# A change to a kernel

A Trainium2 kernel in raw Bass. Each change is traced through the code before it is run; then its result is given, and at the end why.

## The inputs

From the reference program:

~~~python
D_MODEL = 1024
BATCH = 1
SEQ = 512
DEPTH = 2
N_MEM = 256
NORM_EPS = 1e-6
NEG_INF = -1e30
ATTN_BLOCK = 128
LRU_WIDTH = 1024
LRU_BLOCKS = 16
LRU_BLOCK_DIM = LRU_WIDTH // LRU_BLOCKS
CONV_WIDTH = 4
LRU_C = 8.0
LRU_A_MIN = 0.9
LRU_A_MAX = 0.999
DIL_GROUPS = ((128, 1), (512, 4), (2048, 16))
DIL_HEADS = 4
DIL_HEAD_DIM = 128
DIL_WIDTH = DIL_HEADS * DIL_HEAD_DIM
DIL_QKV = len(DIL_GROUPS) * DIL_WIDTH
MEM_HEADS = 4
MEM_HEAD_DIM = 64
MEM_WIDTH = MEM_HEADS * MEM_HEAD_DIM
NSA_HEADS = 16
NSA_KV_GROUPS = 2
NSA_HEADS_PER_GROUP = NSA_HEADS // NSA_KV_GROUPS
NSA_HEAD_DIM = 64
NSA_WIDTH = NSA_HEADS * NSA_HEAD_DIM
NSA_KV = NSA_KV_GROUPS * NSA_HEAD_DIM
CMP_BLOCK = 32
CMP_STRIDE = 16
SLC_BLOCK = 64
SLC_TOP_N = 8
WIN_SIZE = 512
PHI_HIDDEN = 256
SEL_FORCE = 1e6
N_EVEN = (DEPTH + 1) // 2
N_ODD = DEPTH // 2
HAWK_IN_SPLITS = (LRU_WIDTH, LRU_WIDTH, DIL_QKV, DIL_QKV, DIL_QKV, DIL_WIDTH, MEM_WIDTH, MEM_WIDTH)
HAWK_IN = sum(HAWK_IN_SPLITS)
MEM_LEN = 256
def setup_inputs(seed=0):
    out = dict(first_inputs(seed))
    for name, value in second_inputs(seed + 1).items():
        if name != "x":
            out[name + "_2"] = value
    return out
def setup_inputs(seed=0):
    import zlib
    import numpy as np
    out = dict(_drawn_inputs(seed))
    spreads = {}
    factors = {'hawk_norm': 5.693,
     'hawk_gate_a_b': 8.0,
     'hawk_gate_x_b': 8.0,
     'hawk_mem_norm': 8.0,
     'nsa_norm': 7.273,
     'nsa_pe_k': 8.0,
     'nsa_pe_v': 2.949,
     'nsa_mem_norm': 8.0,
     'mem_2': 3.609,
     'lambda_q1_2': 4.649,
     'lambda_k1_2': 4.924,
     'lambda_q2_2': 8.0,
     'lambda_k2_2': 6.804,
     'diff_subln_g_2': 38.924,
     'w_mem_kv_2': 3.529,
     'w_br_mem_2': 3.528,
     'router_bias_2': 6.895}
    for name, (base, spread) in spreads.items():
        noise = np.random.default_rng([zlib.crc32(name.encode()), seed]).standard_normal(out[name].shape)
        drawn = base * np.exp(spread * noise) if base else spread * noise
        out[name] = __import__('jax').numpy.asarray(drawn.astype(out[name].dtype))
    for name, factor in factors.items():
        out[name] = (out[name] * factor).astype(out[name].dtype)
    return out
~~~

## The kernel

This version passes the check below. Parts that the changes do not touch are left out, as marked.

~~~python
import itertools
from collections import namedtuple
from contextlib import ExitStack, contextmanager
import concourse.bass as bass
import numpy as np
from concourse import mybir
F32 = mybir.dt.float32
F32R = mybir.dt.float32r
I32 = mybir.dt.int32
ALU = mybir.AluOpType
ACT = mybir.ActivationFunctionType
AX_X = mybir.AxisListType.X
P = 128
BANK = 512
SEQ = 512
TT = SEQ // P
D = 1024
DK = D // P
N_MEM = 256
MT = N_MEM // P
BIG = 1e30
LRU = 1024
CONV_W = 4
HAWK_COLS = dict(xa=0, za=1024, q=2048, k=3584, v=5120, zb=6656, qm=7168, zm=7424)
DIL_GROUPS, DIL_HEADS, DIL_HD = 3, 4, 128
# ... lines 26 to 29 left out
NSA_HEADS, NSA_GROUPS, NSA_HD = 16, 2, 64
# ... lines 31 to 33 left out
NSA_OUT = 1280
# ... lines 35 to 38 left out
N_EXPERTS, N_EGROUPS, PER_GROUP, D_FF = 16, 4, 4, 512
# ... lines 40 to 52 left out
    ps = ident = columns = w_slots = col = fetched = n_fetched = expert_fetched = router_loaded = None
@contextmanager
def stage(nc, *names):
    sems, every, number = {}, [], next(stages)
    for name in names:
        base, _, n = name.partition("*")
# ... lines 59 to 67 left out
def Tensors(nc):
    with ExitStack() as stack:
        def make(name, shape, dtype=F32):
            t = stack.enter_context(nc.sbuf_tensor(f"{name}_{next(tensors_made)}", shape, dtype))
            places[t.name] = (nc, nc.sbuf_base - 4 * int(np.prod(shape[1:])))
            return t
        yield make
# ... lines 75 to 88 left out
def as_r(ap):
    t = ap.tensor
    if t.name not in rounded_views:
        nc, offset = places[t.name]
        rounded_views[t.name] = nc.alloc_sbuf_tensor_at(f"{t.name}_r", list(t.shape), F32R, offset=offset)
    return bass.AP(rounded_views[t.name], ap.offset, ap.ap)
# ... lines 95 to 97 left out
    return bag(hi=sb(f"{name}_hi", [P, k, n]), lo=sb(f"{name}_lo", [P, k, n]))
def three_passes(pe, out, left, right, start, stop):
    pe.matmul(out, as_r(left[1]), as_r(right[0]), start=start, stop=False)
    pe.matmul(out, as_r(left[0]), as_r(right[1]), start=False, stop=False)
    return pe.matmul(out, as_r(left[0]), as_r(right[0]), start=False, stop=stop)
def split(dve, hi, lo, rounded, at, done):
    dve.tensor_copy(as_r(hi), lo).then_inc(rounded, 1)
    dve.wait_ge(rounded, at)
    dve.tensor_tensor(as_r(lo), lo, as_r(hi).bitcast(F32), ALU.subtract).then_inc(done, 1)
def weight_part(m, slot):
    w = m.w_slots[slot]
    return w[:, 0:4, :], w[:, 4:8, :]
def rows_of(w, k0, ks, col, n):
    return w[k0 * P:(k0 + ks) * P, col:col + n].rearrange("(k p) n -> p k n", p=P)
def fetch_ahead(nc, m, pieces):
    with stage(nc) as (block, s):
        @block.sync
        def _(sp):
            for slot, src in enumerate(pieces):
                sp.dma_start(weight_part(m, slot)[1][:, 0:src.shape[1], 0:src.shape[2]], src).then_inc(m.fetched, 16)
    m.n_fetched += len(pieces)
def take_fetched(sp, m, loaded):
    sp.wait_ge(m.fetched, 16 * m.n_fetched)
    sp.sem_inc(loaded, 16)
def job_pieces(job):
    return [rows_of(job["w"], 4 * slot, 4, job["col"], job["width"]) for slot in range(2)]
def projection(nc, m, xT, jobs, ahead=False, beside=None, angles=None, rider=None):
    ps = m.ps
    Chunk = namedtuple("Chunk", "job c per tile low turn wn read")
    plan, tiles, lows, turns, weighted, read = [], 0, 0, 0, 0, 0
    rider = rider or bag(names=(), dve={}, act={}, act_first=None, pool=None, sync=None)
    def tiles_of(job):
        if job["kind"] in "MG":
            return len(job["parts"])
        return job["width"] // P if job["kind"] == "T" else job.get("ntok", SEQ) // P
# ... lines 133 to 135 left out
    for job in jobs:
        for c in range(job["chunks"]):
            per = tiles_of(job)
            plan.append(Chunk(job, c, per, tiles, lows, turns, weighted, read))
            tiles += per
            if job["kind"] != "G":
                weighted, read = weighted + 1, tiles
            turns += per if job.get("turn") else 0
            lows += sum(has_low(job, j) for j in range(per))
    def bank_of(n, j):
        job = plan[n].job
# ... lines 147 to 153 stand in the diff
        kind, col, w, first_col, toks_of = job["kind"], j * P, job["width"], 0, [j]
        if kind == "M":
# ... lines 156 to 162 stand in the diff
                    cols = slice(col, col + P)
                    mm = three_passes(pe, ps[:, bank:bank + ntok], (hi[:, k, cols], lo[:, k, cols]),
                                      (x.hi[:, row, 0:ntok], x.lo[:, row, 0:ntok]), row == 0, row == DK - 1)
                else:
                    toks, cols = slice(t * P, (t + 1) * P), slice(first_col, first_col + w)
                    mm = three_passes(pe, ps[:, bank + at * w:bank + (at + 1) * w], (x.hi[:, row, toks], x.lo[:, row, toks]),
# ... lines 169 to 175 stand in the diff
            for n, (job, c, per, tile, low, turn, wn, read) in enumerate(plan):
                if job["kind"] == "G":
                    continue
                w = job["width"]
                for slot in range(2):
                    if ahead and n == 0:
                        take_fetched(sp, m, s.weights_loaded[slot])
                        continue
                    if wn and slot == 0:
                        sp.wait_ge(s.slot_read, wn)
                    elif wn:
                        sp.wait_ge(s.tile_ready, read)
                    sp.dma_start(weight_part(m, slot)[1][:, :, 0:w], rows_of(job["w"], 4 * slot, 4, job["col"] + c * w, w)).then_inc(
                        s.weights_loaded[slot], 16)
                if n == 0 and rider.sync:
                    rider.sync(sp, s)
        @block.vector
        def _(dve):
            def take_low(n):
                job, c, per, tile, low, turn, wn, read = plan[n]
                for j in range(per):
                    if has_low(job, j):
                        dve.wait_ge(s.tile_taken, tile + j + 1)
                        low_of = job["low"][j] if job["kind"] == "M" else job["low"]
                        low_of(dve, bank_of(n, j), c, j).then_inc(s.tile_split, 1)
            def take_turned(n):
                job, c, per, tile, low, turn, wn, read = plan[n]
# ... lines 203 to 205 left out
                for j in range(per):
# ... lines 207 to 214 left out
                    if j:
                        low_of_turned(raw, hi, scale, c, j - 1, turn)
                low_of_turned(raw, hi, scale, c, per - 1, turn)
            def low_of_turned(raw, hi, scale, c, j, turn):
# ... lines 219 to 224 stand in the diff
                if beside and n >= beside[0]:
                    dve.wait_ge(s.tile_taken, plan[n - 1].tile)
# ... lines 227 to 238 stand in the diff
                        next(work, None)
                        next(work, None)
                if n:
                    take_turned(n - 1)
            take_low(len(plan) - 1)
            for _ in work:
                pass
            if "last" in rider.dve:
                rider.dve["last"](dve, s)
        @block.tensor
        def _(pe):
            for n, (job, c, per, tile, low, turn, wn, read) in enumerate(plan):
                if n >= 2:
                    pe.wait_ge(s.tile_taken, plan[n - 1].tile)
                    if plan[n - 1].low:
                        pe.wait_ge(s.tile_split, plan[n - 1].low)
                    if plan[n - 1].turn:
                        pe.wait_ge(s.crossed, plan[n - 1].turn)
                if job["kind"] == "G":
                    job["ready"](pe, s)
# ... lines 259 to 266 stand in the diff
                        for i in range(before.per):
                            pe.wait_ge(s.tile_taken, before.tile + i + 1)
                            pe.matmul(bank_of(n - 1, i), m.late.rotate[:, :], before.job["turn"].raw[:, 4 * before.c + i, :],
                                      start=True, stop=True).then_inc(s.rotated, 1)
                mm.then_inc(s.slot_read, 1)
                pe.wait_ge(s.weights_split[1], 2 * wn + 2)
                for j in range(per):
                    products(pe, n, j, 1).then_inc(s.tile_ready, 1)
        @block.scalar
        def _(act):
            def take_turned(n):
                job, c, per, tile, low, turn, wn, read = plan[n]
                if job.get("turn"):
                    for j in range(per):
# ... lines 281 to 286 stand in the diff
                if n:
                    take_turned(n - 1)
                if job["kind"] == "G":
                    job["before"](act, s)
                for j in range(per):
                    act.wait_ge(s.tile_ready, tile + j + 1)
                    job["take"](act, bank_of(n, j), c, j).then_inc(s.tile_taken, 1)
                if n in rider.act:
                    rider.act[n](act, s)
        @block.gpsimd
        def _(pool):
            for n, (job, c, per, tile, low, turn, wn, read) in enumerate(plan):
                if job.get("turn"):
                    for j in range(per):
                        raw = job["turn"].raw[:, 4 * c + j, :]
                        pool.wait_ge(s.rotated, turn + j + 1)
                        pool.tensor_tensor(raw, raw, angles.cos, ALU.mult).then_inc(s.straight, 1)
            if rider.pool:
                rider.pool(pool, s)
def take_T(dst, func=ACT.Copy, first=0, per=4, scale=1.0):
    return lambda act, bank, c, j: act.activation(dst[:, per * c + (first + j), :], bank, func, scale=scale)
def take_N(dst, func=ACT.Copy, width=512):
    return lambda act, bank, c, j: act.activation(
        dst[:, j, c * width:(c + 1) * width], bank, func)
# ... lines 311 to 315 left out
def to_columns(nc, m, src, tiles, dst, gain=None, pair=None):
    n = src.shape[2] // P
    width = tiles * P
    with stage(nc, "turned", "taken", "split") as (block, s):
        @block.tensor
        def _(pe):
            for k in range(n):
                if k >= 8:
                    pe.wait_ge(s.split if pair else s.taken, k - 7)
                for t in range(tiles):
                    mm = pe.transpose(m.ps[:, (k % 8) * BANK + t * P:(k % 8) * BANK + (t + 1) * P],
                                      src[:, t, k * P:(k + 1) * P], m.ident[:, :])
                mm.then_inc(s.turned, 1)
        @block.scalar
        def _(act):
            for k in range(n):
                act.wait_ge(s.turned, k + 1)
                bank = m.ps[:, (k % 8) * BANK:(k % 8) * BANK + width]
                to = as_r(pair.hi[:, k, 0:width]) if pair else dst[k][:, 0:width]
                scale = 1.0 if gain is None else gain[:, k:k + 1]
                act.activation(to, bank, ACT.Copy, scale=scale).then_inc(s.taken, 1)
        if pair:
            @block.vector
            def _(dve):
                for k in range(n):
                    dve.wait_ge(s.taken, k + 1)
                    bank = m.ps[:, (k % 8) * BANK:(k % 8) * BANK + width]
                    dve.scalar_tensor_tensor(out=as_r(pair.lo[:, k, 0:width]), in0=bank,
                                             scalar=1.0 if gain is None else gain[:, k:k + 1],
                                             in1=as_r(pair.hi[:, k, 0:width]).bitcast(F32), op0=ALU.mult, op1=ALU.subtract).then_inc(s.split, 1)
# ... lines 346 to 352 left out
def layer_norm_rows(nc, m, x, gain, shift, fetch=None):
    with Tensors(nc) as sb, stage(nc, "row_loaded", "totalled", "averaged", "centred", "squared", "shifted",
# ... lines 355 to 367 left out
        def _(sp):
            sp.dma_start(g[:, :], gain.partition_broadcast(P)).then_inc(s.row_loaded, 16)
            sp.dma_start(b[:, :], shift.partition_broadcast(P)).then_inc(s.row_loaded, 16)
            if fetch:
                fetch(sp)
        @block.scalar
        def _(act):
            for t in range(TT):
                act.activation(scratch[:, t, :], x[:, t, :], ACT.Copy, accum_out=sums[:, t:t + 1]).then_inc(s.totalled, 1)
            for t in range(TT):
                act.wait_ge(s.averaged, 2)
                act.activation(squared[:, t, :], x[:, t, :], ACT.Square, bias=minus_mean[:, t:t + 1],
                               accum_out=squares[:, t:t + 1]).then_inc(s.squared, 1)
            act.wait_ge(s.shifted, 1)
            act.activation(root[:, :], var[:, :], ACT.Sqrt).then_inc(s.rooted, 1)
        @block.vector
        def _(dve):
            dve.wait_ge(s.totalled, TT)
            dve.tensor_scalar(mean[:, :], sums[:, :], 1.0 / D, None, ALU.mult).then_inc(s.averaged, 1)
            dve.tensor_scalar(minus_mean[:, :], sums[:, :], -1.0 / D, None, ALU.mult).then_inc(s.averaged, 1)
            dve.wait_ge(s.averaged, 2)
            dve.wait_ge(s.row_loaded, 32)
            for t in range(TT):
                dve.scalar_tensor_tensor(out=scratch[:, t, :], in0=x[:, t, :], scalar=mean[:, t:t + 1], in1=g[:, :],
                                         op0=ALU.subtract, op1=ALU.mult).then_inc(s.centred, 1)
            dve.wait_ge(s.squared, TT)
            dve.tensor_scalar(var[:, :], squares[:, :], 1.0 / D, LN_EPS, ALU.mult, ALU.add).then_inc(s.shifted, 1)
# ... lines 395 to 406 left out
def output_pieces(w):
    return [rows_of(w, k0, ks, 0, 512) for k0, ks in pieces_of(w.shape[0] // P)[:2]]
def output_product(nc, m, yT, w, x, rescale=1.0, ahead=False, rider=None):
    K = len(yT)
# ... lines 411 to 417 stand in the diff
            if rider.sync:
# ... lines 419 to 425 stand in the diff
                src = rows_of(w, k0, ks, n * 512, 512)
                sp.dma_start(weight_part(m, q % 2)[1][:, 0:ks, :], src).then_inc(s.weights_loaded[q % 2], 16)
        @block.tensor
# ... lines 429 to 449 stand in the diff
            done = 0
            def add(n):
                for t in range(TT):
                    dve.wait_ge(s.read, TT * ((n + 1) * per_half - 1) + t + 1)
                    cols = x[:, t, n * 512:(n + 1) * 512]
                    bank = 4 * n + t
# ... lines 456 to 469 stand in the diff
                    rider.dve[q](dve, s)
            add(1)
def running(values):
    return [0] + list(itertools.accumulate(values))
def unit_counts(units):
    return bag(pieces=running(len(u["pieces"]) for u in units),
# ... lines 476 to 478 left out
               products=running(u.get("products") is not None for u in units),
# ... lines 480 to 482 left out
def piece(mms, at, n, col, stat=0, parts=1, ready=None):
    return bag(mms=mms, at=at, n=n, col=col, stat=stat, parts=parts, ready=ready)
def unit(kind, pieces, chunks, closes=True, scales=True, mixes=False, **more):
    return dict(more, kind=kind, pieces=pieces, chunks=chunks, closes=closes, scales=scales, mixes=mixes)
def column_attention(nc, m, units, n_sets, lag, n_buf, n_slots, mode, tables=None, finish_by="dve", minus_lam=None,
                     zero_rows=(), zeros=None):
    ps = m.ps
# ... lines 490 to 493 left out
    width = 1280
# ... lines 495 to 497 left out
    with Tensors(nc) as sb, stage(nc, "scores_ready", "scanned", "spread_found", "exp_done", "factors_done", "weighed", "scaled",
# ... lines 499 to 501 left out
        for _ in range(n_buf + 2 - 6):
# ... lines 503 to 534 left out
        def _(sp):
            for rows in zero_rows:
                sp.dma_start(rows.rearrange("(b p) d -> p b d", p=P),
                             zeros[:, :].unsqueeze(1).broadcast_to([P, MAX_BLOCKS, D])).then_inc(s.cleared, 16)
            if zero_rows:
                sp.wait_ge(s.cleared, 16 * len(zero_rows))
        @block.tensor
        def _(pe):
# ... lines 543 to 568 left out
            def product(k):
# ... lines 570 to 580 left out
                products = u["products"](by_key[k % 2], cmp_keys)
# ... lines 582 to 593 left out
        def _(dve):
            count = 0
            def link(ins):
                nonlocal count
                count += 1
                ins.then_inc(s.step, 1)
# ... lines 600 to 658 left out
                        dve.tensor_tensor(w_, w_, u["gate"], ALU.mult).then_inc(s.weighed, 1)
# ... lines 660 to 671 left out
                        dve.tensor_copy(key_place(k, c), ps[:, c["at"]:c["at"] + c["n"]]).then_inc(s.copied_dve, 1)
# ... lines 673 to 688 left out
        def _(act):
            def exponent(k):
                u = units[k]
                slot = k % n_slots
                if u["kind"] == "plain":
                    wait_room(act, k)
                for n, p in enumerate(u["pieces"]):
# ... lines 696 to 701 left out
                    else:
                        for i in range(p.parts):
                            at = p.stat + i
                            ins = act.activation(part(p, e(k, p), i), part(p, score_ap(p), i), ACT.Exp,
# ... lines 706 to 731 left out
        def _(pool):
# ... lines 733 to 740 left out
            def scale(k):
                u = units[k]
                w = wt[:, k % n_slots, :]
                for n, p in enumerate(u["pieces"]):
                    if u["kind"] == "cmp":
                        blocks = e(k, p).rearrange("p (a n) -> p a n", n=32)
                        ins = pool.tensor_tensor(blocks, blocks, w.unsqueeze(2).broadcast_to([P, 16, 32]), ALU.mult)
# ... lines 748 to 790 left out
    per = P // hd
# ... lines 792 to 804 left out
def gated_by(yT, first=0):
# ... lines 806 to 825 left out
    K = LRU // P
# ... lines 827 to 876 left out
        def product(pe, bank, j):
            c = 2 * p + j // 2
            return pe.matmul(bank, blocks[j % 2][:, c, :], xc[:, c, :], start=True, stop=True)
# ... lines 880 to 886 left out
        return dict(kind="G", chunks=1, width=BANK, parts=range(4), ready=ready, product=product, before=before, take=take)
# ... lines 888 to 935 left out
        xT = columns_pair(sb, "hawk_xT", DK, SEQ)
        lruT = sb("lru_T", [P, DK, SEQ])
        w = a["hawk_w_in"][0]
        def job(name, chunks, width, kind, take, skip=0):
# ... lines 940 to 973 left out
        yT = [lruT[:, k, :] for k in range(DK)] + [restT[:, k, :] for k in range(DIL_HEADS + 2)]
# ... lines 975 to 981 left out
    placed, at = [], 0
# ... lines 983 to 989 left out
def normed_columns(nc, m, x, gain, xT, mem, mem_gain, memT, rows, pieces, blank=(), start=None):
# ... lines 991 to 1088 left out
        def _(pool):
            for t in blank:
                pool.memset(t[:, :, :, :], 0.0)
# ... lines 1092 to 1108 left out
        at = (0, 256, 256 + SEQ, 256 + 2 * SEQ)
        with stage(nc, "loaded") as (block, s):
            @block.sync
            def _(sp):
                for g, name in enumerate(("dist_near", "dist_by4", "dist_by16")):
                    sp.dma_start(dist[:, at[g]:at[g + 1]], a[name]).then_inc(s.loaded, 16)
                sp.wait_ge(s.loaded, 48)
# ... lines 1116 to 1168 left out
        def _(sp):
            for i, name in enumerate("kv"):
                sp.dma_start(w1[i], a[f"nsa_phi_{name}_w1"][0].rearrange("(k p) n -> p k n", p=P)).then_inc(s.w1_loaded[i], 16)
            w2k = a["nsa_phi_k_w2"][0].rearrange("(k p) n -> p k n", p=P)
            for h in range(2):
                sp.dma_start(w2[0][:, :, 64 * h:64 * h + 64], w2k).then_inc(s.w2_loaded, 16)
            sp.dma_start(w2[1][:, :, :], a["nsa_phi_v_w2"][0].rearrange("(k p) n -> p k n", p=P)).then_inc(s.w2_loaded, 16)
# ... lines 1176 to 1221 left out
        def _(act):
            for n in range(4):
                act.wait_ge(s.offset, n + 1)
                blocks = m.ps[:, (4 + n) * BANK:(4 + n) * BANK + NSA_GROUPS * n_col].rearrange("p (g n) -> p g n", n=n_col)
                act.activation(hid[:, n, :].rearrange("p (g n) -> p g n", n=N_CMP), blocks[:, :, 0:N_CMP], ACT.Silu,
                               bias=off[:, n:n + 1]).then_inc(s.hidden, 1)
def stack_halves(dst, per, scale=1.0):
# ... lines 1229 to 1233 left out
    def low(dve, bank, c, j):
        for h in range(2):
            n = 2 * (per * c + j) + h
            ins = dve.scalar_tensor_tensor(out=as_r(dst[64:128, n, :]), in0=bank[64 * h:64 * h + 64, :], scalar=scale,
                                           in1=as_r(dst[0:64, n, :]).bitcast(F32), op0=ALU.mult, op1=ALU.subtract)
        return ins
    return bag(hi=hi, low=low)
def twice_halves(dst, per=1):
    def hi(act, bank, c, j):
        for h in range(2):
            n = 2 * (per * c + j) + h
            for to in range(2):
                ins = act.activation(as_r(dst[64 * to:64 * to + 64, n, 0, :]), bank[64 * h:64 * h + 64, :], ACT.Copy)
        return ins
    def low(dve, bank, c, j):
        for h in range(2):
            n = 2 * (per * c + j) + h
            for to in range(2):
                ins = dve.tensor_tensor(as_r(dst[64 * to:64 * to + 64, n, 1, :]), bank[64 * h:64 * h + 64, :],
                                        as_r(dst[64 * to:64 * to + 64, n, 0, :]).bitcast(F32), ALU.subtract)
        return ins
    return bag(hi=hi, low=low)
# ... lines 1256 to 1262 left out
def nsa_layer(nc, m, a, x, moe):
# ... lines 1264 to 1266 left out
    with Tensors(nc) as sb:
        yT = sb("nsa_yT", [P, NSA_OUT // P, SEQ])
        with Tensors(nc) as sb1:
            qs = sb1("q_stack", [P, NSA_HEADS, SEQ])
            kc, vc = (sb1(n, [P, NSA_GROUPS, SEQ + CMP_BLOCK]) for n in ("kc", "vc"))
            ks, kw = (sb1(n, [P, NSA_GROUPS, 2, SEQ]) for n in ("ks", "kw"))
# ... lines 1273 to 1275 left out
            with Tensors(nc) as sb2:
                xT = columns_pair(sb2, "nsa_xT", DK, SEQ)
# ... lines 1278 to 1298 left out
        with Tensors(nc) as sb1:
            output_product(nc, m, [yT[:, k, :] for k in range(NSA_OUT // P)], a["nsa_w_out"][0], x, ahead=True,
                           rider=tables_rider(sb1, m, a))
def alibi_slopes(n):
    return [float(v) for v in np.exp2(-8.0 * np.arange(1, n + 1) / n).astype(np.float32)]
def nsa_attention(nc, m, a, qs, ks, kw, k_cmp, vs, vw, v_cmp, gates, yT, moe):
    with Tensors(nc) as sb:
# ... lines 1306 to 1313 left out
            def _(sp):
                sp.dma_start(causal[:, :], a["dist_causal"]).then_inc(s.loaded, 16)
                sp.dma_start(cmp_tab[:, :, :], a["dist_cmp"]).then_inc(s.loaded, 16)
                sp.dma_start(sees_any[:, :], a["sees_any"]).then_inc(s.loaded, 16)
                sp.wait_ge(s.loaded, 48)
            @block.gpsimd
            def _(pool):
                pool.memset(zeros[:, :], 0.0)
            @block.vector
            def _(dve):
                dve.wait_ge(s.loaded, 48)
                g = gates[:, 0, 0:3 * NSA_HEADS:3]
                dve.tensor_scalar(g, g, sees_any[:, 0:1], None, ALU.mult)
        units, unit_of = [], {}
        for q in range(NSA_HEADS // 4):
# ... lines 1329 to 1336 left out
            for h in range(4 * q, 4 * q + 4):
                for b, (k_, v_) in enumerate(((ks, vs), (kw, vw))):
                    first, last = h % 2 == 0 and b == 0, h % 2 == 1 and b == 1
                    def products(keys, cmp_keys, h=h, v_=v_, g=g, q=q, first=first):
                        cmp = [(v_cmp[:, g, (h % 4) // 2, :], cmp_keys[:, q % 2, :], 0, SEQ)] if first else []
                        at = 64 if h % 2 == 0 else 0
                        return cmp + causal_products(keys, lambda j: v_[:, j, g, at:at + P])
# ... lines 1344 to 1354 left out
        def build_quad(pool, q):
            for n in range(4):
                ins = pool.tensor_scalar(quads[:, q % 2, :, n, :], cmp_tab[:, :, :], -slopes[4 * q + n], 1.0, ALU.mult, ALU.mult)
# ... lines 1358 to 1361 left out
def tables_rider(sb, m, a):
# ... lines 1363 to 1399 left out
    def mem_low(ks):
        def run(dve, s):
            for k in ks:
                dve.wait_ge(s.mem_taken, k + 1)
                dve.tensor_tensor(as_r(memT.lo[:, k, :]), m.ps[:, bank_of(k):bank_of(k) + N_MEM], as_r(memT.hi[:, k, :]).bitcast(F32),
                                  ALU.subtract).then_inc(s.mem_split, 1)
        return run
    def act(eng, s):
        for k in range(DK):
            eng.wait_ge(s.mem_turned, k + 1)
            eng.activation(as_r(memT.hi[:, k, :]), m.ps[:, bank_of(k):bank_of(k) + N_MEM], ACT.Copy).then_inc(s.mem_taken, 1)
# ... lines 1411 to 1417 left out
    def link(dve, s, ins):
        counts["step"] += 1
        ins.then_inc(s.table_step, 1)
# ... lines 1421 to 1459 left out
def diff_attention(nc, m, a, q, k, v, minus_lam):
    with Tensors(nc) as sb:
# ... lines 1462 to 1464 left out
            def _(sp):
                sp.dma_start(mask[:, :], a["mask_causal"]).then_inc(s.loaded, 16)
                sp.wait_ge(s.loaded, 16)
        def score_mms(h, c):
            rows = slice(64 * c, 64 * c + 64)
            def mms(out, t):
                toks, keys = slice(t * P, (t + 1) * P), slice(0, (t + 1) * P)
# ... lines 1472 to 1485 left out
def gated_conv(dve, step, cb, cc, cu, z, weights, yT):
    K = CONV2 // P
# ... lines 1488 to 1491 left out
    for j in range(3):
        if j:
            dve.wait_ge(step, 2 + K * j)
        for k in range(K):
            col = weights[:, j * K + k:j * K + k + 1]
            if j == 0:
                ins = dve.tensor_scalar(yT[:, k, :], z[:, k, 0:SEQ], col, None, ALU.mult)
            else:
                ins = dve.scalar_tensor_tensor(out=yT[:, k, :], in0=z[:, k, j:j + SEQ], scalar=col, in1=yT[:, k, :],
                                               op0=ALU.mult, op1=ALU.add)
            ins.then_inc(step, 1)
        yield
    dve.wait_ge(step, 2 + 3 * K)
    dve.tensor_tensor(yT[:, :, :], yT[:, :, :], cb[:, :, :], ALU.mult)
    yield
def merge_branches(nc, m, xT, w_gates, branches, norm, mergedT):
    steps = [(n, b) for n in range(2) for b in range(3)]
    pieces = []
    for q, (n, b) in enumerate(steps):
        pieces += [(q, True, 0, False), (q, True, 4, True)]
# ... lines 1512 to 1518 stand in the diff
        prod = sb("prod", [P, 2, SEQ])
        y_hi = [sb("branch_hi", [P, b.tiles, SEQ]) for b in branches]
        sq = y_hi[2]
        picker = sb("head_picker", [P, DA_HEADS, DA_HEADS])
# ... lines 1523 to 1525 left out
        for b in branches:
            y_base.append(y_base[-1] + b.tiles)
        @block.sync
        def _(sp):
            for r, (q, gate, k0, last) in enumerate(pieces):
# ... lines 1531 to 1536 stand in the diff
                    src = rows_of(branches[b].w, k0, 4, n * 512, 512)
                sp.dma_start(weight_part(m, r % 2)[1], src).then_inc(
                    s.weights_loaded[r % 2], 16)
        @block.tensor
        def _(pe):
            def norm_sums():
                pe.wait_ge(s.picker_ready, 2)
                for h in range(DA_HEADS):
                    pe.wait_ge(s.squared, h + 1)
                    mm = pe.matmul(m.ps[0:DA_HEADS, 4 * BANK:5 * BANK], picker[:, h, :], sq[:, h, :], start=h == 0, stop=h == DA_HEADS - 1)
                mm.then_inc(s.summed, 1)
            def norm_spread():
                pe.wait_ge(s.norm_step, 6)
                for h in range(DA_HEADS):
                    bank = (4 + h % 4) * BANK
                    if h >= 4:
# ... lines 1553 to 1566 stand in the diff
                    right_hi, right_lo = y_hi[b], branches[b].y
                    pe.wait_ge(s.y_split, y_base[b] + k0 + 4)
                for j in range(4):
                    if k0 == 0 and q:
                        pe.wait_ge(s.gated if gate else s.multiplied, 4 * (q - 1) + j + 1)
                    bank = (j if gate else 4 + j) * BANK
                    for k in range(4):
                        mm = three_passes(pe, m.ps[:, bank:bank + BANK], (hi[:, k, j * P:(j + 1) * P], lo[:, k, j * P:(j + 1) * P]),
                                          (right_hi[:, k0 + k, :], right_lo[:, k0 + k, :]), k0 + k == 0, last and k == 3)
                    mm.then_inc(s.read, 1)
        @block.gpsimd
        def _(pool):
            pool.memset(picker[:, :, :], 0.0).then_inc(s.picker_ready, 1)
            pool.wait_ge(s.picker_ready, 1)
# ... lines 1581 to 1588 stand in the diff
                for j in range(4):
                    act.wait_ge(s.read, 4 * last_of[q, True] + j + 1)
                    if q:
                        act.wait_ge(s.multiplied, 4 * (q - 1) + j + 1)
                    act.activation(sig[:, j, :], m.ps[:, j * BANK:(j + 1) * BANK], ACT.Sigmoid).then_inc(s.gated, 1)
        @block.vector
        def _(dve):
# ... lines 1596 to 1603 left out
                dve.tensor_scalar(inv[:, :], inv[:, :], norm.factor, None, ALU.mult).then_inc(s.norm_step, 1)
            def scale_heads():
                for h in range(DA_HEADS):
                    bank = (4 + h % 4) * BANK
                    dve.wait_ge(s.spread, h + 1)
# ... lines 1609 to 1616 stand in the diff
                for k in range(branches[b].tiles):
                    counts[0] += 1
                    split(dve, y_hi[b][:, k, :], branches[b].y[:, k, :], s.rounded, counts[0], s.y_split)
            def merge(q):
                n, b = steps[q]
                for j in range(4):
                    dve.wait_ge(s.gated, 4 * q + j + 1)
                    dve.wait_ge(s.read, 4 * last_of[q, False] + j + 1)
# ... lines 1625 to 1627 left out
                    if b:
                        dve.wait_ge(s.multiplied, 4 * q + j + 1)
                        if b == 2:
                            dve.wait_ge(s.added, counts[1] - 3)
                        dve.tensor_tensor(dst, dst, prod[:, j % 2, :], ALU.add).then_inc(s.added, 1)
# ... lines 1633 to 1642 stand in the diff
                    split_branch(q)
                if r in merge_after:
                    merge(merge_after[r])
            merge(len(steps) - 1)
ROUTE_SIGNALS = ("col_turned", "col_taken", "logits_made", "logits_out", "logits_back", "step", "centred", "exped", "chosen", "ranked",
                 "placed", "tabled", "copied")
def route(block, s, sb, m, c, xT, x, moe):
    G, E = N_EGROUPS, PER_GROUP
# ... lines 1651 to 1660 left out
    slot = sb("slot", [P, 2, TT])
# ... lines 1662 to 1694 left out
    def _(act):
        for k in range(DK):
            act.wait_ge(s.col_turned, k + 1)
            act.activation(xT[:, k, :], m.ps[:, (k % 6) * BANK:(k % 6 + 1) * BANK], ACT.Copy).then_inc(s.col_taken, 1)
        act.wait_ge(s.logits_made, 1)
        act.activation(lgT[:, :], logit_bank, ACT.Copy).then_inc(s.logits_out, 1)
        act.wait_ge(s.centred, 1)
        act.activation(flat(sc[:, :, :]), flat(lg[:, :, :]), ACT.Exp).then_inc(s.exped, 1)
    @block.gpsimd
    def _(pool):
        pool.wait_ge(s.placed, 1)
        for t in range(TT):
            for i in range(2):
                pool.indirect_dma_start(out=moe.x_rows, out_offset=bass.IndirectOffsetOnAxis(ap=moe.slot[:, i * TT + t:i * TT + t + 1], axis=0),
                                        in_=x[:, t, :], in_offset=None).then_inc(s.copied, 16)
    @block.vector
    def _(dve):
        count = 0
        def link(ins):
            nonlocal count
            count += 1
            ins.then_inc(s.step, 1)
# ... lines 1717 to 1734 left out
        dve.tensor_tensor(lg[:, :, :], lg[:, :, :], spread(best[:, :], N_EXPERTS), ALU.subtract).then_inc(s.centred, 1)
# ... lines 1736 to 1787 left out
def expert_piece(a, layer, expert, p):
    name = ("w_exp_gate_2", "w_exp_up_2", "w_exp_down_2")[p // 2]
    ks = 4 if p < 4 else 2
# ... lines 1791 to 1807 left out
    after = {}
    for job in order:
        if job not in room:
# ... lines 1811 to 1814 left out
    for n, job in enumerate(order):
# ... lines 1816 to 1831 left out
def route_and_run_experts(nc, m, a, layer, x, columns, router, moe, raw, hi):
    F = D_FF // P
    order, room, after, uses = ring_plan()
    at = {job: n for n, job in enumerate(order)}
# ... lines 1836 to 1839 left out
    with Tensors(nc) as sb, stage(nc, *names, f"loaded*{RAW_ROOMS}", *(f"first_{n}" for n in names), "first_loaded*6", "first_y_left", *ROUTE_SIGNALS) as (block, s):
        route(block, s, sb, m, router, columns, x, moe)
        xe = sb("block_x", [P, D])
        xT = [columns_pair(sb, "block_xT", DK, P) for _ in range(2)]
# ... lines 1844 to 2135 left out
        def _(pool):
            for n in range(2 * TT):
                pool.indirect_dma_start(out=rows[:, n, :], out_offset=None, in_=moe.y_rows,
                                        in_offset=bass.IndirectOffsetOnAxis(ap=moe.slot[:, n:n + 1], axis=0)).then_inc(s.fetched[n], 16)
# ... lines 2140 to 2158 left out
        xT = columns_pair(sb, "x_cols", DK, SEQ)
# ... lines 2160 to 2217 left out
        def _(sp):
            sp.dma_start(g[:, :], a["final_norm"].rearrange("(a n) -> a n", a=1).partition_broadcast(P)).then_inc(s.gain_loaded, 16)
        @block.scalar
        def _(act):
            for t in range(TT):
                act.activation(squares[:, t, :], x[:, t, :], ACT.Square, accum_out=sums[:, t:t + 1]).then_inc(s.summed, 1)
            act.wait_ge(s.shifted, 1)
            act.activation(root[:, :], var[:, :], ACT.Sqrt).then_inc(s.rooted, 1)
        @block.vector
        def _(dve):
            dve.wait_ge(s.summed, TT)
            dve.tensor_scalar(var[:, :], sums[:, :], 1.0 / D, NORM_EPS, ALU.mult, ALU.add).then_inc(s.shifted, 1)
            dve.wait_ge(s.rooted, 1)
            dve.reciprocal(inv[:, :], root[:, :]).then_inc(s.inverted, 1)
            dve.wait_ge(s.inverted, 1)
            refine_rsqrt(dve, s.inverted, 1, var[:, :], inv[:, :], root[:, :])
            dve.wait_ge(s.gain_loaded, 16)
            for t in range(TT):
                dve.scalar_tensor_tensor(out=x[:, t, :], in0=x[:, t, :], scalar=inv[:, t:t + 1], in1=g[:, :], op0=ALU.mult, op1=ALU.mult)
# ... lines 2237 to 2268 left out
def program(nc, a, out):
    with Tensors(nc) as sb, nc.psum_tensor("ps", [P, 8 * BANK], F32) as ps:
        m = Chip()
        m.ps, m.col = ps, {}
# ... lines 2273 to 2293 left out
            def _(sp):
                sp.dma_start(out[0].rearrange("(t p) d -> p t d", p=P), x[:, :, :]).then_inc(s.stored, 16)
                sp.wait_ge(s.stored, 16)
# ... lines 2297 to 2309 left out
~~~

## The check

Each version is built for the chip and then run in the instruction-level simulator with its race detector on. The run must end, and the outputs must be finite and agree with the reference within bounds. A version can fail by a data race, a semaphore race, a deadlock, NaN or inf, wrong values, a read of memory that it has not written, or a refusal by the build. The simulator fills memory that was never written with NaN and refuses most reads of bytes that still belong to an earlier tile.

## Change 1, to the kernel above

~~~diff
--- before.py
+++ after.py
@@ -147,7 +147,7 @@
         cols = BANK if job["kind"] in "MG" else job.get("ntok", SEQ) if job["kind"] == "T" else job["width"]
         at = (4 * (n % 2) + j) * BANK
         return ps[:, at:at + cols]
-    def products(pe, n, j, slot):
+    def products(pe, n, j, slot, ks=range(4)):
         job = plan[n].job
         x, (hi, lo) = job.get("x", xT), weight_part(m, slot)
         bank = (4 * (n % 2) + j) * BANK
@@ -156,7 +156,7 @@
             kind, col, w = job["parts"][j]
             first_col, toks_of = col, range(TT)
         for at, t in enumerate(toks_of if kind == "N" else [0]):
-            for k in range(4):
+            for k in ks:
                 row = 4 * slot + k
                 if kind == "T":
                     ntok = job.get("ntok", SEQ)
@@ -169,7 +169,7 @@
                                       (hi[:, k, cols], lo[:, k, cols]), row == 0 and at == 0,
                                       row == DK - 1 and at == len(toks_of) - 1)
         return mm
-    with stage(nc, "weights_loaded*2", "rounded", "weights_split*2", "slot_read", "tile_ready", "tile_taken",
+    with stage(nc, "weights_loaded*2", "rounded", "weights_split*2", "first_rounded", "first_split", "slot_read", "tile_ready", "tile_taken",
                "tile_split", "rotated", "straight", "crossed", "summed", "hi_taken", "lo_taken", "beside", *rider.names) as (block, s):
         @block.sync
         def _(sp):
@@ -219,6 +219,14 @@
                 dve.wait_ge(s.hi_taken, turn + j + 1)
                 dve.scalar_tensor_tensor(out=as_r(raw[:, 4 * c + j, :]), in0=angles.turned[:, (turn + j) % 2, :], scalar=scale,
                                          in1=as_r(hi[:, 4 * c + j, :]).bitcast(F32), op0=ALU.mult, op1=ALU.subtract).then_inc(s.lo_taken, 1)
+            def low_of_first():
+                hi, lo = weight_part(m, 0)
+                w = plan[0].job["width"]
+                for k in range(4):
+                    dve.wait_ge(s.first_rounded, k + 1)
+                    dve.tensor_tensor(as_r(lo[:, k, 0:w]), lo[:, k, 0:w], as_r(hi[:, k, 0:w]).bitcast(F32),
+                                      ALU.subtract).then_inc(s.first_split, 1)
+            low_of_first()
             work = beside[1](dve, s.beside) if beside else iter(())
             for n, (job, c, per, tile, low, turn, wn, read) in enumerate(plan):
                 w = job["width"]
@@ -227,12 +235,12 @@
                 for slot in range(2):
                     if slot and n:
                         take_low(n - 1)
-                    if job["kind"] != "G":
+                    if job["kind"] != "G" and (n or slot):
                         dve.wait_ge(s.weights_loaded[slot], 16 * wn + 16)
                         hi, lo = weight_part(m, slot)
                         for k in (0, 2):
                             split(dve, hi[:, k:k + 2, 0:w], lo[:, k:k + 2, 0:w], s.rounded,
-                                  4 * wn + (2 * slot + k // 2 + 1), s.weights_split[slot])
+                                  4 * wn + (2 * slot + k // 2 - 1), s.weights_split[slot])
                     if (n, slot) in rider.dve:
                         rider.dve[n, slot](dve, s)
                     if beside and n >= beside[0]:
@@ -259,8 +267,14 @@
                     for j in range(per):
                         job["product"](pe, bank_of(n, j), j).then_inc(s.tile_ready, 1)
                     continue
-                pe.wait_ge(s.weights_split[0], 2 * wn + 2)
-                for j in range(per):
+                if n:
+                    pe.wait_ge(s.weights_split[0], 2 * wn)
+                else:
+                    for k in range(4):
+                        pe.wait_ge(s.first_split, k + 1)
+                        for j in range(per):
+                            mm = products(pe, 0, j, 0, [k])
+                for j in range(per if n else 0):
                     mm = products(pe, n, j, 0)
                     if j == 0 and n and plan[n - 1].job.get("turn"):
                         before = plan[n - 1]
@@ -281,6 +295,11 @@
                         act.wait_ge(s.summed, turn + j + 1)
                         act.activation(as_r(job["turn"].hi[:, 4 * c + j, :]), angles.turned[:, (turn + j) % 2, :], ACT.Copy,
                                        scale=job["turn"].scale).then_inc(s.hi_taken, 1)
+            act.wait_ge(s.weights_loaded[0], 16)
+            for k in range(4):
+                hi, lo = weight_part(m, 0)
+                w = plan[0].job["width"]
+                act.activation(as_r(hi[:, k, 0:w]), lo[:, k, 0:w], ACT.Copy).then_inc(s.first_rounded, 1)
             if rider.act_first:
                 rider.act_first(act, s)
             for n, (job, c, per, tile, low, turn, wn, read) in enumerate(plan):
@@ -411,7 +430,8 @@
     steps = [(n, k0, ks) for n in range(2) for k0, ks in pieces_of(K)]
     per_half = len(steps) // 2
     rider = rider or bag(names=(), sync=None, pe={}, dve={}, act=None)
-    with Tensors(nc) as sb, stage(nc, "weights_loaded*2", "rounded", "y_split", "weights_split", "read", *rider.names) as (block, s):
+    with Tensors(nc) as sb, stage(nc, "weights_loaded*2", "first_loaded*2", "rounded", "y_rounded", "y_split", "first_rounded", "first_split",
+                                  "weights_split", "read", *rider.names) as (block, s):
         hi = sb("y_hi", [P, K, SEQ])
         @block.sync
         def _(sp):
@@ -419,7 +439,13 @@
                 rider.sync(sp, s)
             for q, (n, k0, ks) in enumerate(steps):
                 if ahead and q < 2:
-                    take_fetched(sp, m, s.weights_loaded[q])
+                    take_fetched(sp, m, s.weights_loaded[1] if q else s.first_loaded[0])
+                    if not q:
+                        sp.sem_inc(s.first_loaded[1], 16)
+                    continue
+                if q == 0:
+                    for k in (0, 2):
+                        sp.dma_start(weight_part(m, 0)[1][:, k:min(k + 2, ks), :], rows_of(w, k, min(2, ks - k), 0, 512)).then_inc(s.first_loaded[k // 2], 16)
                     continue
                 if q >= 2:
                     sp.wait_ge(s.read, TT * (q - 1))
@@ -429,21 +455,38 @@
         def _(pe):
             for q, (n, k0, ks) in enumerate(steps):
                 w_hi, w_lo = weight_part(m, q % 2)
-                pe.wait_ge(s.y_split, k0 + ks)
-                pe.wait_ge(s.weights_split, q + 1)
-                for t in range(TT):
+                def product(t, k):
                     toks = slice(t * P, (t + 1) * P)
                     bank = 4 * n + t
+                    return three_passes(pe, m.ps[:, bank * BANK:(bank + 1) * BANK],
+                                        (hi[:, k0 + k, toks], yT[k0 + k][:, toks]), (w_hi[:, k, :], w_lo[:, k, :]),
+                                        k0 + k == 0, k0 + k == K - 1)
+                if q == 0:
                     for k in range(ks):
-                        mm = three_passes(pe, m.ps[:, bank * BANK:(bank + 1) * BANK],
-                                          (hi[:, k0 + k, toks], yT[k0 + k][:, toks]), (w_hi[:, k, :], w_lo[:, k, :]),
-                                          k0 + k == 0, k0 + k == K - 1)
-                    mm.then_inc(s.read, 1)
+                        pe.wait_ge(s.y_split, k + 1)
+                        pe.wait_ge(s.first_split, k + 1)
+                        for t in range(TT):
+                            mm = product(t, k)
+                            if k == ks - 1:
+                                mm.then_inc(s.read, 1)
+                else:
+                    pe.wait_ge(s.y_split, k0 + ks)
+                    pe.wait_ge(s.weights_split, q)
+                    for t in range(TT):
+                        for k in range(ks):
+                            mm = product(t, k)
+                        mm.then_inc(s.read, 1)
                 if q in rider.pe:
                     rider.pe[q](pe, s)
-        if rider.act:
-            @block.scalar
-            def _(act):
+        @block.scalar
+        def _(act):
+            w_hi, w_lo = weight_part(m, 0)
+            for k in range(K):
+                if k < steps[0][2]:
+                    act.wait_ge(s.first_loaded[k // 2], 16)
+                    act.activation(as_r(w_hi[:, k, :]), w_lo[:, k, :], ACT.Copy).then_inc(s.first_rounded, 1)
+                act.activation(as_r(hi[:, k, :]), yT[k], ACT.Copy).then_inc(s.y_rounded, 1)
+            if rider.act:
                 rider.act(act, s)
         @block.vector
         def _(dve):
@@ -456,14 +499,17 @@
                     dve.scalar_tensor_tensor(out=cols, in0=cols, scalar=rescale,
                                              in1=m.ps[:, bank * BANK:(bank + 1) * BANK], op0=ALU.mult, op1=ALU.add)
             for q, (n, k0, ks) in enumerate(steps):
-                if n == 0:
-                    for k in range(k0, k0 + ks):
-                        done += 1
-                        split(dve, hi[:, k, :], yT[k], s.rounded, done, s.y_split)
                 w_hi, w_lo = weight_part(m, q % 2)
-                dve.wait_ge(s.weights_loaded[q % 2], 16 * (q // 2) + 16)
-                done += 1
-                split(dve, w_hi[:, 0:ks, :], w_lo[:, 0:ks, :], s.rounded, done, s.weights_split)
+                for k in range(k0, k0 + ks) if n == 0 else ():
+                    if q == 0:
+                        dve.wait_ge(s.first_rounded, k + 1)
+                        dve.tensor_tensor(as_r(w_lo[:, k, :]), w_lo[:, k, :], as_r(w_hi[:, k, :]).bitcast(F32), ALU.subtract).then_inc(s.first_split, 1)
+                    dve.wait_ge(s.y_rounded, k + 1)
+                    dve.tensor_tensor(as_r(yT[k]), yT[k], as_r(hi[:, k, :]).bitcast(F32), ALU.subtract).then_inc(s.y_split, 1)
+                if q:
+                    dve.wait_ge(s.weights_loaded[q % 2], 16 * ((q + 1) // 2))
+                    done += 1
+                    split(dve, w_hi[:, 0:ks, :], w_lo[:, 0:ks, :], s.rounded, done, s.weights_split)
                 if q == per_half:
                     add(0)
                 if q in rider.dve:
@@ -1512,7 +1558,8 @@
         K = branches[b].tiles
         pieces += [(q, False, k, k + 4 == K) for k in range(0, K, 4)]
     last_of = {(q, gate): r for r, (q, gate, k0, last) in enumerate(pieces) if last}
-    with Tensors(nc) as sb, stage(nc, "weights_loaded*2", "rounded", "y_split", "weights_split", "read", "gated",
+    with Tensors(nc) as sb, stage(nc, "weights_loaded*2", "first_loaded*2", "early_rounded", "first_split", "rounded", "y_split",
+                                  "weights_split", "read", "gated",
                                   "multiplied", "added", "picker_ready", "squared", "summed", "norm_step", "rooted", "spread",
                                   "normed") as (block, s):
         sig = sb("sig", [P, 4, SEQ])
@@ -1531,6 +1578,10 @@
                 n, b = steps[q]
                 if r >= 2:
                     sp.wait_ge(s.read, 4 * (r - 1))
+                if r == 0:
+                    for k in (0, 2):
+                        sp.dma_start(weight_part(m, 0)[1][:, k:k + 2, :], rows_of(w_gates, k, 2, branches[b].gate * D, 512)).then_inc(s.first_loaded[k // 2], 16)
+                    continue
                 if gate:
                     src = rows_of(w_gates, k0, 4, branches[b].gate * D + n * 512, 512)
                 else:
@@ -1553,14 +1604,23 @@
                         pe.wait_ge(s.normed, h - 3)
                     pe.matmul(m.ps[:, bank:bank + BANK], m.ident[0:DA_HEADS, h:h + 1].broadcast_to([DA_HEADS, P]), inv[:, :],
                               start=True, stop=True).then_inc(s.spread, 1)
-            norm_sums()
             for r, (q, gate, k0, last) in enumerate(pieces):
                 n, b = steps[q]
                 hi, lo = weight_part(m, r % 2)
+                if r == 0:
+                    for k in range(4):
+                        pe.wait_ge(s.first_split, k + 1)
+                        for j in range(4):
+                            mm = three_passes(pe, m.ps[:, j * BANK:(j + 1) * BANK], (hi[:, k, j * P:(j + 1) * P], lo[:, k, j * P:(j + 1) * P]),
+                                              (xT.hi[:, k, :], xT.lo[:, k, :]), k == 0, False)
+                            if k == 3:
+                                mm.then_inc(s.read, 1)
+                    norm_sums()
+                    continue
                 if r == 2:
                     norm_spread()
                     pe.wait_ge(s.normed, DA_HEADS)
-                pe.wait_ge(s.weights_split, r + 1)
+                pe.wait_ge(s.weights_split, r)
                 if gate:
                     right_hi, right_lo = xT.hi, xT.lo
                 else:
@@ -1581,8 +1641,19 @@
             pool.memset(flat(picker[:, :, :])[:, 0:DA_HEADS * DA_HEADS:DA_HEADS + 1], 1.0).then_inc(s.picker_ready, 1)
         @block.scalar
         def _(act):
+            def round_early(hi, lo):
+                for k in range(4):
+                    act.activation(as_r(hi[:, k, :]), lo[:, k, :], ACT.Copy).then_inc(s.early_rounded, 1)
+            hi, lo = weight_part(m, 0)
+            for k in (0, 2):
+                act.wait_ge(s.first_loaded[k // 2], 16)
+                for i in (k, k + 1):
+                    act.activation(as_r(hi[:, i, :]), lo[:, i, :], ACT.Copy).then_inc(s.early_rounded, 1)
             for h in range(DA_HEADS):
                 act.activation(sq[:, h, :], norm.y[:, h, :], ACT.Square).then_inc(s.squared, 1)
+            act.wait_ge(s.weights_loaded[1], 16)
+            round_early(*weight_part(m, 1))
+            round_early(y_hi[0], branches[0].y)
             act.wait_ge(s.norm_step, 1)
             act.activation(root, var, ACT.Sqrt).then_inc(s.rooted, 1)
             for q in range(len(steps)):
@@ -1609,8 +1680,14 @@
                     dve.scalar_tensor_tensor(out=norm.y[:, h, :], in0=norm.y[:, h, :], scalar=norm.gain, in1=m.ps[:, bank:bank + BANK],
                                              op0=ALU.mult, op1=ALU.mult).then_inc(s.normed, 1)
                 dve.wait_ge(s.normed, DA_HEADS)
+            def low_early(at, hi, lo, done):
+                for k in range(4):
+                    dve.wait_ge(s.early_rounded, at + k + 1)
+                    ins = dve.tensor_tensor(as_r(lo[:, k, :]), lo[:, k, :], as_r(hi[:, k, :]).bitcast(F32), ALU.subtract)
+                    if done or k == 3:
+                        ins.then_inc(done or s.weights_split, 1)
             def split_weights(r):
-                dve.wait_ge(s.weights_loaded[r % 2], 16 * (r // 2) + 16)
+                dve.wait_ge(s.weights_loaded[r % 2], 16 * ((r + 1) // 2))
                 counts[0] += 1
                 split(dve, *weight_part(m, r % 2), s.rounded, counts[0], s.weights_split)
             def split_branch(b):
@@ -1633,10 +1710,14 @@
                         counts[1] += 1
             merge_after = {min(last_of[q, False] + 1, len(pieces) - 1): q for q in range(len(steps) - 1)}
             for r, (q, gate, k0, last) in enumerate(pieces):
-                split_weights(r)
                 if r == 0:
+                    low_early(0, *weight_part(m, 0), s.first_split)
+                elif r == 1:
+                    low_early(4, *weight_part(m, 1), None)
+                    low_early(8, y_hi[0], branches[0].y, s.y_split)
                     invert()
-                    split_branch(0)
+                else:
+                    split_weights(r)
                 if r == 2:
                     scale_heads()
                 if q in (1, 2) and gate and k0 == 4:
~~~

### Trace

1. The hunks, in order.
- `products` gains `ks`; its loop runs `for k in ks`.
- `projection` gains `first_rounded` and `first_split`.
- DVE: `low_of_first` works on slot 0 of chunk 0, the loop skips (n=0, slot 0), and the `rounded` constant goes from +1 to -1.
- PE: chunk 0 slot 0 runs k-outer, and later chunks wait for `2 * wn`.
- ACT rounds slot 0 of chunk 0 before `act_first`.
- `output_product`: new `first_loaded*2`, `y_rounded`, `first_rounded`, `first_split`. SP splits load 0, PE runs step 0 k-outer, ACT rounds weights 0 and all y, DVE only subtracts there.
- `merge_branches`: new `first_loaded*2`, `early_rounded`, `first_split`. Piece 0 is loaded in two parts, `norm_sums` moves after piece 0, ACT rounds pieces 0 and 1 and branch 0, and `invert` moves to r=1.

2. Projection counts. `split` adds one to `rounded` per call and waits for `at`. First calls: wn=0, slot 1, k=0 gives 0+2+0-1 = 1; k=2 gives 2; wn=1, slot 0 gives 3 and 4; wn=1, slot 1 gives 5 and 6. These are running totals. `weights_split[0]` now receives two per chunk from wn=1, so its value after wn is `2 * wn`, which is PE's wait. `weights_split[1]` still reaches 2, 4, 6, matching `2 * wn + 2`. The counts agree.

3. Who writes slot 0 of chunk 0? SP loads lo and raises `weights_loaded[0]` to 16, by DMA or by `take_fetched`. ACT waits for 16, copies lo[k] to hi[k] and adds to `first_rounded`. DVE waits for k+1 and writes lo[k] in place. PE waits for `first_split` k+1 and reads both. ACT's read of lo[k] precedes DVE's write through `first_rounded`. The width is `plan[0].job["width"]` throughout, the width SP loads.

4. Does k-outer order damage PSUM accumulation? Each j has its own bank, (4*(n%2)+j)*BANK. Where a part of an M job puts several tokens in one bank, `start` holds only for `row == 0 and at == 0`. For k=0 the at=0 matmul clears the bank's bits, the others find clear bits and overwrite, and k=1 adds everywhere. The Trainium skill's PSUM page gives exactly this: `first_mm` only on the first matmul issued in the bank, later groups on disjoint columns. The sums are whole.

5. Can slot 0 be reloaded early? `mm.then_inc(s.slot_read, 1)` now sits on the k=3, last-j matmul of chunk 0. The TensorE page says matmuls complete in program order, so `slot_read` 1 covers every read of slot 0, and ACT and DVE accesses precede those matmuls. For n=0 the second loop is `range(0)`, so `mm` keeps the right value. Nothing is left open.

6. Could ACT's new prefix block something? It waits only for SP's first load, which has no wait before it except `m.fetched` from an earlier stage. `rider.act_first` follows, and DVE's `low_of_first` needs only that prefix. No cycle arises.

7. `output_product` loads. Step 0 no longer adds to `weights_loaded[0]`. Values: q=1 puts [1] at 16 and DVE waits 16*(2//2)=16; q=2 puts [0] at 16 and the wait is 16*(3//2)=16; q=3 gives 32 and 32; q=4 gives [0]=32 and 16*(5//2)=32. With `ahead`, q=0 raises both `first_loaded` entries and q=1 raises `weights_loaded[1]`. `weights_split` reaches q after step q, the value PE waits for. `done` counts only the weight splits, and `rounded` receives nothing else. `pieces_of` is left out; a first piece of four rows fits every printed index.

8. y operands. ACT writes hi[k] from yT[k] and adds to `y_rounded`; DVE waits k+1, overwrites yT[k] and adds to `y_split`. For q=1, with k0=4 and ks=4, PE waits 8 and DVE has added 8. In step 0 PE increments `read` at `k == ks - 1` once per t, four in all, so SP's `TT * (q - 1)` = 4 at q=2 and `add`'s thresholds hold. Each t has its own bank with start at k=0.

9. Is `rider.act` now starved? It follows ACT's K copies, which wait only for `first_loaded`. `rider.sync` precedes those loads on SP, and its lines are left out. PE's `rider.pe[q]` and DVE's `rider.dve[q]` keep their places after step q. The printed `act` waits for `mem_turned` from PE, and PE's step 0 needs only the copies ahead of it. No printed cycle exists.

10. Merge counts. `early_rounded`: piece 0 gives 1 to 4, piece 1 gives 5 to 8, branch 0 gives 9 to 12; `low_early` waits from offsets 0, 4 and 8. For piece 1 only k=3 adds to `weights_split`. The Trainium skill's tensor page calls the DVE queue strict FIFO, and `stack_halves` signals on its last instruction in the same manner, so one increment covers four. `weights_split` is 1 at r=1, 2 at r=2, matching `r`. `weights_loaded[0]` first reaches 16 at r=2; the wait is 16*(3//2)=16.

11. Does moving `norm_sums` disturb banks or close a cycle? Piece 0 writes banks 0 to 3, `norm_sums` bank 4, piece 1 banks 0 to 3 again, and the first write to 4 to 7 is `norm_spread` at r=2, behind `norm_step` 6. ACT squares before waiting for piece 1, so PE reaches `summed`; DVE then runs both `low_early` calls and `invert`; ACT reaches the square root after its twelve copies. Every wait points backward.

12. Does `low_early(8, ...)` cover branch 0? It handles four tiles, while the removed `split_branch(0)` handled `branches[0].tiles`. PE waits `y_base[0] + k0 + 4`, so eight tiles would stall. The tile count is left out. Likewise `root` and `var` are defined in left-out lines; an alias with `y_hi[0]` would matter because its rounding now precedes `invert`. Neither is shown to be wrong. Branch 0 was previously split before `scale_heads`, so rounding it unnormalised is unchanged.

13. Operands: ACT Copy into float32r SBUF views and DVE subtracts on equal partitions occur elsewhere in the kernel. No tensor is added.

14. Forecast: no printed line leads to a failure. The riskiest new access is DVE's in-place write of branch 0 and weight lo tiles beside ACT's reads, closed by `dve.wait_ge(s.early_rounded, at + k + 1)`. The remaining doubt is the hidden tile count and aliases; a pass is expected.

Verdict before the run: it passes the check (chance of passing: 86 in 100).

### Result

The version passed the check.

## Why change 1 passed

A near version failed with a semaphore race:

~~~text
SemaphoreRace: Activation (I-13431) waits for semaphore $105 first_loaded_26_0 >= 16, which can be met by SP (I-12315) (incremented it to 16) and also by SP (I-12316) (incremented it to 32): on hardware the wait may pass after either.
~~~

From that version to this one:

~~~diff
--- before.py
+++ after.py
@@ -431,5 +431,5 @@
     per_half = len(steps) // 2
     rider = rider or bag(names=(), sync=None, pe={}, dve={}, act=None)
-    with Tensors(nc) as sb, stage(nc, "weights_loaded*2", "first_loaded", "rounded", "y_rounded", "y_split", "first_rounded", "first_split",
+    with Tensors(nc) as sb, stage(nc, "weights_loaded*2", "first_loaded*2", "rounded", "y_rounded", "y_split", "first_rounded", "first_split",
                                   "weights_split", "read", *rider.names) as (block, s):
         hi = sb("y_hi", [P, K, SEQ])
@@ -440,11 +440,11 @@
             for q, (n, k0, ks) in enumerate(steps):
                 if ahead and q < 2:
-                    take_fetched(sp, m, s.weights_loaded[1] if q else s.first_loaded)
+                    take_fetched(sp, m, s.weights_loaded[1] if q else s.first_loaded[0])
                     if not q:
-                        sp.sem_inc(s.first_loaded, 16)
+                        sp.sem_inc(s.first_loaded[1], 16)
                     continue
                 if q == 0:
                     for k in (0, 2):
-                        sp.dma_start(weight_part(m, 0)[1][:, k:min(k + 2, ks), :], rows_of(w, k, min(2, ks - k), 0, 512)).then_inc(s.first_loaded, 16)
+                        sp.dma_start(weight_part(m, 0)[1][:, k:min(k + 2, ks), :], rows_of(w, k, min(2, ks - k), 0, 512)).then_inc(s.first_loaded[k // 2], 16)
                     continue
                 if q >= 2:
@@ -484,5 +484,5 @@
             for k in range(K):
                 if k < steps[0][2]:
-                    act.wait_ge(s.first_loaded, 16 * (k // 2) + 16)
+                    act.wait_ge(s.first_loaded[k // 2], 16)
                     act.activation(as_r(w_hi[:, k, :]), w_lo[:, k, :], ACT.Copy).then_inc(s.first_rounded, 1)
                 act.activation(as_r(hi[:, k, :]), yT[k], ACT.Copy).then_inc(s.y_rounded, 1)
@@ -1559,5 +1559,5 @@
         pieces += [(q, False, k, k + 4 == K) for k in range(0, K, 4)]
     last_of = {(q, gate): r for r, (q, gate, k0, last) in enumerate(pieces) if last}
-    with Tensors(nc) as sb, stage(nc, "weights_loaded*2", "first_loaded", "early_rounded", "first_split", "rounded", "y_split",
+    with Tensors(nc) as sb, stage(nc, "weights_loaded*2", "first_loaded*2", "early_rounded", "first_split", "rounded", "y_split",
                                   "weights_split", "read", "gated",
                                   "multiplied", "added", "picker_ready", "squared", "summed", "norm_step", "rooted", "spread",
@@ -1581,5 +1581,5 @@
                 if r == 0:
                     for k in (0, 2):
-                        sp.dma_start(weight_part(m, 0)[1][:, k:k + 2, :], rows_of(w_gates, k, 2, branches[b].gate * D, 512)).then_inc(s.first_loaded, 16)
+                        sp.dma_start(weight_part(m, 0)[1][:, k:k + 2, :], rows_of(w_gates, k, 2, branches[b].gate * D, 512)).then_inc(s.first_loaded[k // 2], 16)
                     continue
                 if gate:
@@ -1647,5 +1647,5 @@
             hi, lo = weight_part(m, 0)
             for k in (0, 2):
-                act.wait_ge(s.first_loaded, 8 * k + 16)
+                act.wait_ge(s.first_loaded[k // 2], 16)
                 for i in (k, k + 1):
                     act.activation(as_r(hi[:, i, :]), lo[:, i, :], ACT.Copy).then_inc(s.early_rounded, 1)
~~~

The place that could most easily break is the first weight tile, now loaded by two SP DMAs so that ACT can round its first half early. No wait orders the completions of those DMAs. Here each has its own semaphore: `.then_inc(s.first_loaded[k // 2], 16)` in `output_product` and `merge_branches`, matched by `act.wait_ge(s.first_loaded[k // 2], 16)`. Each wait has one source, and 16 means that half has landed.

The near version put both on one `first_loaded`, with thresholds `16 * (k // 2) + 16` and `8 * k + 16`, both 16 and then 32. The message says a wait for 16 "can be met by" SP's increment to 16 and also by its increment to 32. Such a wait races only when the increment it did not count is ordered neither after the wait nor after the increments it counted, and the second DMA's increment is ordered after neither. For the two DMAs the Trainium skill's DMA page gives the reason: two DMAs in flight on one semaphore can fill the count between them before the first has landed, so each needs its own. The message names neither the function nor the kind of increment. Both functions put two DMAs on the one semaphore, and in the `ahead` path of `output_product` two SP `sem_inc` calls stood in their place; the repair separates every such pair.

`weights_loaded` stays shared across pieces, but from the third piece on SP waits for `s.read` before reusing a slot. The near version's effect on a chip: not run.

The trace in hindsight. The forecast was right, but the trace never tested the real risk. Step 7 covered `first_loaded` only as both entries raised under `ahead`; it never asked whether one wait could be met by two loads, and step 14 called DVE's in-place write of the branch 0 and weight lo tiles the riskiest access.

Step 11 is false in "the first write to 4 to 7 is `norm_spread` at r=2": `norm_sums` writes bank 4 first, after piece 0, as the same step says; no harm follows.

Steps 7, 9 and 12 rested on left-out lines: `pieces_of`, the rider's SP and PE sides, the tile count and the `root` and `var` aliases. The pass settles these for the simulator only.

To carry over. When one load is split into several DMAs so that a consumer may start on the first part, check that each part in flight has its own semaphore, not rising thresholds on a shared one, unless each later part's increment is ordered after the earlier wait or after the increments that wait counted.
